# A change to a kernel

A Trainium2 kernel in raw Bass. Each change is traced through the code before it is run; then its result is given, and at the end why.

## The inputs

From the reference program:

~~~python
D_MODEL = 1024
BATCH = 1
SEQ = 1024
DEPTH = 2
DEC_BATCH = 8
DEC_SEQ = 4
PAST_LEN = 4096
PAGE_SIZE = 128
N_MIXERS = 2
N_ATTN_LAYERS = (DEPTH + 1) // 2
N_MLSTM_LAYERS = DEPTH // 2
N_META = 16
EPS = 1e-6
ATT_HEADS = 16
ATT_KV_HEADS = 4
ATT_GROUP = ATT_HEADS // ATT_KV_HEADS
ATT_HEAD_DIM = D_MODEL // ATT_HEADS
WINDOW = 128
ATT_BLOCK = 128
NUM_BUCKETS = 32
MAX_DISTANCE = 128
ML_HEADS = 4
ML_DK = (D_MODEL // 2) // ML_HEADS
ML_DV = D_MODEL // ML_HEADS
ML_CHUNK = 64
GATE_SOFTCAP = 15.0
D_FF = 4 * D_MODEL
kernel_name = "hybrid_swa_sink_mlstm_decoder_step"
~~~

The reference program's inputs, by name, type and shape:

~~~text
x_prompt: float32 [1, 1024, 1024]
x_sample: float32 [8, 4, 1024]
cache_k: float32 [1, 8, 128, 4, 64]
cache_v: float32 [1, 8, 128, 4, 64]
state_C: float32 [1, 8, 4, 128, 256]
state_n: float32 [1, 8, 4, 128]
state_m: float32 [1, 8, 4]
meta_tokens: float32 [16, 1024]
rel_table: float32 [32, 16]
norm_mix: float32 [2, 1024]
norm_mlp: float32 [2, 1024]
attn_w_qkv: float32 [1, 1024, 1536]
attn_q_norm: float32 [1, 64]
attn_k_norm: float32 [1, 64]
attn_sinks: float32 [1, 16]
attn_w_o: float32 [1, 1024, 1024]
mlstm_w_in: float32 [1, 1024, 3072]
mlstm_w_gate: float32 [1, 1024, 8]
mlstm_b_gate: float32 [1, 8]
mlstm_out_norm: float32 [1, 1024]
mlstm_w_out: float32 [1, 1024, 1024]
mlp_w_up: float32 [2, 1024, 4096]
mlp_w_down: float32 [2, 4096, 1024]
~~~

## The kernel

This version passes the check below. Parts that the changes do not touch are left out, as marked.

~~~python
from contextlib import ExitStack
import numpy as np
import concourse.bass as bass
from concourse import mybir
F32 = mybir.dt.float32
F32R = mybir.dt.float32r
ACT = mybir.ActivationFunctionType
ALU = mybir.AluOpType
AX = mybir.AxisListType.X
P = 128
D = 1024
KC = D // P
SEQ, META, NB, NS = 1024, 16, 8, 4
SAMPLE = NB * NS
BLK = 128
# ... lines 16 to 19 left out
TG = 358
TP = 3 * TG
# ... lines 22 to 57 left out
    for u0 in (U_MLP0, U_MLP1):
        if u0 <= u < u0 + 8 * SLICES:
            return (u - u0) % 8 >= 4
    return False
def shape_constants():
    c = {}
    c["ident"] = np.eye(P, dtype=np.float32)
    c["ones"] = np.ones((P, P), np.float32)
    two = np.zeros((P, P), np.float32)
    two[:HD, :HD] = 1.0
    two[HD:, HD:] = 1.0
    c["head_ones"] = two
    j, t = np.arange(P)[:, None], np.arange(P)[None, :]
    c["causal"] = np.where(j <= t, 0.0, NEG).astype(np.float32)
    js, ts = j[:SAMPLE], t[:, :SAMPLE]
    own = (js // NS == ts // NS) & (js <= ts)
    c["own_causal"] = np.zeros((P, SAMPLE), np.float32)
    c["own_causal"][:SAMPLE] = np.where(own, 0.0, NEG)
    c["pair"] = np.zeros((P, MH), np.float32)
    for h in range(MH):
        c["pair"][h, h] = c["pair"][32 + h, h] = 1.0
    return c
def bucket_constant():
    out = np.zeros((BUCKETS + 1, LINE), np.float32)
    exact = BUCKETS // 2
    for e in range(LINE):
        dist = 2 * BLK - 1 - e
        if 0 <= dist <= WIN:
            b = dist if dist < exact else exact + int(
                np.log(dist / exact) / np.log(MAX_DISTANCE / exact) * (BUCKETS - exact) + 1e-6)
            out[min(b, BUCKETS - 1), e] = 1.0
        else:
            out[BUCKETS, e] = NEG
    return out
def scan_constant():
    keep = np.ones((MH, TP), np.float32)
    keep[:, 0:SEQ:BLK] = 0.0
    keep[:, COL_S:COL_M:NS] = 0.0
    keep[:, COL_M] = 0.0
    return keep
CONST = shape_constants()
CONST_AT, _n = {}, 0
for _k, _v in CONST.items():
    CONST_AT[_k] = (_n, _n + _v.shape[1])
    _n += _v.shape[1]
CONST_COLS = _n
def build(nc, a, out, scratch):
    with ExitStack() as ctx:
        R0 = 16512
        R1 = R0 + 37024
        R2 = R1 + 34368
        R3 = R2 + 34368
        RAW = R3 + 34368
        WHI = RAW + 16384
        WLO = WHI + 16384
        R4 = WLO + 16384
        BUF = 4320
        RC = R4 + 4 * BUF
        def at(name, offset, shape, dt=F32):
            return nc.alloc_sbuf_tensor_at(name, shape, dt, offset=offset)
        x = at("x", R0, [P, KC, TP])
        x_tok = at("x_tok", R1, [P, TILES, D])
        h_hi = at("h_hi", R1, [P, KC, TP], F32R)
        h_lo = at("h_lo", R2, [P, KC, TP], F32R)
        act_hi = at("act_hi", R3, [P, 4, TP], F32R)
        act_lo = at("act_lo", R3 + 4 * TP * 4, [P, 4, TP], F32R)
        raw = at("raw", RAW, [P, 2, 2048])
# ... lines 125 to 130 stand in the diff
        relu_sq = at("relu_sq", R4 + 3 * BUF, [P, TP])
        head_rstd = at("head_rstd", R4 + 3 * BUF, [P, 3, TG])
        q = at("q", R3, [P, KC, TP])
        kn = at("kn", R0, [P, 2, TP])
        v_tok = at("v_tok", R0 + 8608, [P, TILES, KH * HD])
        bias = at("bias", R0 + 8608 + 9216, [P, QH, 2 * BLK])
        v_meta = at("v_meta", R0 + 8608 + 9216 + 16384, [META, KH * HD])
        vT = [at(f"vT{i}", R4 + i * BUF, [P, TP]) for i in range(2)]
        cst = at("cst", RC, [P, CONST_COLS])
        at_c = RC + (CONST_COLS * 4 + 31) // 32 * 32
        gains = at("gains", at_c, [P, 5, KC])
        qk_gain = at("qk_gain", at_c + 320, [P, 2])
        gain_rows = at("gain_rows", at_c + 352, [5 * KC, P])
        sinks = at("sinks", at_c + 160, [P, QH])
# ... lines 145 to 150 stand in the diff
        head_ones = cst[:, slice(*CONST_AT["head_ones"])]
        ps = ctx.enter_context(nc.psum_tensor("ps", [P, 8, 512], F32))
        def grp(ap):
            return ap.rearrange("p (g n) -> p g n", g=3)
        def grp1(ap):
            return ap[:, 0:COL_M].rearrange("p (g n) -> p g n", g=3)
        def rstd1(rows=slice(0, P)):
            return grp1(rstd[rows, :, :].rearrange("p g n -> p (g n)"))
        def sem(name):
            return ctx.enter_context(nc.semaphore(name))
        x_in = [sem(f"x_in{c}") for c in range(TILES)]
        ident_in, gains_in, const_in = sem("ident_in"), sem("gains_in"), sem("const_in")
        gains_t, gains_ready = sem("gains_t"), sem("gains_ready")
        xt_ready = sem("xt_ready")
        x_by_act, x_by_dve = sem("x_by_act"), sem("x_by_dve")
        raw_in = [sem("raw_in0"), sem("raw_in1")]
        w_hi_ready, w_lo_ready = sem("w_hi_ready"), sem("w_lo_ready")
        out_ready = sem("out_ready")
        out_free = sem("out_free")
        norm_sq, norm_acc, norm_summed = sem("norm_sq"), sem("norm_acc"), sem("norm_summed")
# ... lines 171 to 177 stand in the diff
        line_out = sem("line_out")
        cache_t, cache_c, stored = sem("cache_t"), sem("cache_c"), sem("stored")
        kv_out = sem("kv_out")
        raw_k8 = raw[:, :, :].rearrange("p s (k n) -> p s k n", k=8)
        raw_k4 = raw[:, :, :].rearrange("p s (k n) -> p s k n", k=4)
        raw_per = [16] * 2 + [64] * 4 + [64] * 4 + [16] * 200
        def raw_target(r):
            return sum(raw_per[r % 2:r + 1:2])
        def raw_unit(j, slot, down):
            if down:
                return raw_k4[:, slot, :, 256 * j:256 * j + 256]
            return raw_k8[:, slot, :, 128 * j:128 * j + 128]
        def unit_view(w, slot, down):
            return w[:, slot, :].rearrange("p (k n) -> p k n", k=4 if down else 8)
        def split_hi(act, slot, rslot, j, down, raw_wait, outs_wait):
            act.wait_ge(raw_in[rslot], raw_wait)
            if outs_wait is not None:
                act.wait_ge(out_ready, outs_wait)
            nc.scalar.activation(unit_view(w_hi, slot, down), raw_unit(j, rslot, down),
                                 ACT.Copy).then_inc(w_hi_ready, 1)
        def split_lo(dve, slot, rslot, j, down, hi_wait):
            dve.wait_ge(w_hi_ready, hi_wait)
            nc.vector.tensor_tensor(unit_view(w_lo, slot, down), raw_unit(j, rslot, down),
                                    unit_view(w_hi, slot, down).bitcast(F32), ALU.subtract
                                    ).then_inc(w_lo_ready, 1)
        def split_hi_static(act, u):
            if u < U_END:
                split_hi(act, u % 4, (u // 2) % 2, u % 2, is_down(u), raw_target(u // 2),
                         outs_through(u - 4) if u >= 4 else None)
        def split_lo_static(dve, u):
            if u < U_END:
                split_lo(dve, u % 4, (u // 2) % 2, u % 2, is_down(u), u + 1)
        def out_banks(n):
            return 3 * (n % 2)
        def chunk_mms(slot, k, kc, cols, bank, hi, lo, k_of, start, stop, w=TG):
            wh = w_hi[:, slot, :].rearrange("p (k n) -> p k n", k=kc)[:, k, cols]
            wl = w_lo[:, slot, :].rearrange("p (k n) -> p k n", k=kc)[:, k, cols]
            for g in range(3):
                o = ps[:, bank + g, 0:w]
                c = slice(g * w, g * w + w)
                nc.tensor.matmul(o, wh, hi[:, k_of, c], start=start, stop=False)
                nc.tensor.matmul(o, wh, lo[:, k_of, c], start=False, stop=False)
            for g in range(3):
                last = nc.tensor.matmul(ps[:, bank + g, 0:w], wl, hi[:, k_of, g * w:g * w + w],
                                        start=False, stop=stop)
            return last
        def w_block(w, slot, k, kc, cols):
            return w[:, slot, :].rearrange("p (k n) -> p k n", k=kc)[:, k, cols]
        def pass_hi(slot, k, kc, cols, bank, hi, start, width):
            for i, w in enumerate((w_hi, w_lo)):
                for g in range(3):
                    nc.tensor.matmul(ps[:, bank + g, 0:width], w_block(w, slot, k, kc, cols),
                                     hi[:, k, g * width:g * width + width], start=start and i == 0, stop=False)
        def pass_lo(slot, k, kc, cols, bank, lo, stop, width):
            for g in range(3):
                last = nc.tensor.matmul(ps[:, bank + g, 0:width], w_block(w_hi, slot, k, kc, cols),
                                        lo[:, k, g * width:g * width + width], start=False, stop=stop)
            return last
        def pe_unit(pe, u, n, hi, lo, sides=None, first_norm=None, side_at=(2, 4, 6), w=TG):
            pe.wait_ge(w_lo_ready, u + 1)
            if n >= 2:
                pe.wait_ge(out_free, n - 1)
            for k in range(KC):
                if first_norm is not None:
                    pe.wait_ge(norm_lo, KC * first_norm + k + 1)
                if sides and k in side_at:
                    sides(side_at.index(k))
                last = chunk_mms(u % 4, k, 8, slice(0, P), out_banks(n), hi, lo, k, k == 0, k == KC - 1, w)
            last.then_inc(out_ready, 1)
        def norm_cols(m):
            return slice(0, COL_M if m == 3 else TP)
        def norm_act(act, m, f, x, h_hi):
            t = norm_cols(m)
            nc.scalar.activation(h_hi[:, f, t], x[:, f, t], ACT.Copy,
# ... lines 252 to 254 left out
            nc.scalar.activation(sq[f % 2][:, t], x[:, f, t], ACT.Square).then_inc(norm_sq, 1)
        def norm_lo_dve(dve, m, f, x, h_hi, h_lo):
            dve.wait_ge(norm_hi, KC * m + f + 1)
            t = norm_cols(m)
            nc.vector.scalar_tensor_tensor(out=h_lo[:, f, t], in0=x[:, f, t], scalar=gains[:, gain_of[m], f:f + 1],
                                           in1=h_hi[:, f, t].bitcast(F32), op0=ALU.mult, op1=ALU.subtract
                                           ).then_inc(norm_lo, 1)
        def norm_acc_dve(dve, m, f):
# ... lines 263 to 265 left out
            first = sq[0] if f == 1 else acc
            t = norm_cols(m)
            nc.vector.tensor_tensor(acc[:, t], first[:, t], sq[f % 2][:, t], ALU.add).then_inc(norm_acc, 1)
        def norm_pe(pe, m, g):
# ... lines 270 to 272 left out
            w = TG1 if m == 3 else TG
            nc.tensor.matmul(ps[:, 6 + g % 2, 0:w], ones, acc[:, g * w:g * w + w], start=True, stop=True
                             ).then_inc(norm_summed, 1)
        def norm_rstd_act(act, m):
            r, w = (rstd1(), TG1) if m == 3 else (rstd[:, :, :], TG)
# ... lines 278 to 283 left out
        def times_rstd(dst, n, scale=1.0, rows=slice(0, P), w=TG):
            r = rstd[rows, :, :] if w == TG else rstd1(rows)
# ... lines 286 to 293 left out
                      (qk_gain[HD * half:HD * half + HD, 1:2], a["attn_k_norm"].rearrange("a d -> d a"))]
        for s in range(4):
            gp, ip = divmod(s, 2)
            small += [(sinks[:, 4 * s:4 * s + 4].rearrange("p (a b) -> p a b", a=2),
                       bass.AP(a["attn_sinks"].tensor, 8 * gp + 2 * ip, [[0, P], [4, 2], [1, 2]]))]
        def load_x(sp):
            for c in range(TILES):
                if c < NBLK:
                    sp.dma_start(x_tok[:, c, :], a["x_prompt"][0, c * P:c * P + P, :]).then_inc(x_in[c], 16)
                else:
                    sp.dma_start(x_tok[0:SAMPLE, c, :], a["x_sample"].rearrange("b s d -> (b s) d")
                                 ).then_inc(x_in[c], 16)
                    sp.dma_start(x_tok[SAMPLE:LAST, c, :], a["meta_tokens"]).then_inc(x_in[c], 16)
        def x_tile_wait(eng, c):
            eng.wait_ge(x_in[c], 16 if c < NBLK else 32)
        def load_pe(pe):
            pe.wait_ge(ident_in, 16)
            for c in range(TILES):
                x_tile_wait(pe, c)
                n = x_rows(c)
                for half in range(2):
                    i = 2 * c + half
                    if i >= 8:
                        pe.wait_ge((x_by_act, x_by_dve)[half], (i - 8) // 2 + 1)
                    for f in range(4):
                        last = nc.tensor.transpose(ps[:, i % 8, f * P:f * P + n],
                                                   x_tok[0:n, c, (4 * half + f) * P:(4 * half + f + 1) * P],
                                                   ident[0:n, 0:n])
                    last.then_inc(xt_ready, 1)
        def take_x(eng, c, half):
            n = x_rows(c)
            eng.wait_ge(xt_ready, 2 * c + half + 1)
            src = ps[:, (2 * c + half) % 8, :].rearrange("p (f n) -> p f n", f=4)[:, :, 0:n]
            return x[:, 4 * half:4 * half + 4, c * P:c * P + n], src
        def load_qkv(sp, r):
            w = a["attn_w_qkv"][0].rearrange("(k p) n -> p k n", p=P)
            if r >= 2:
                gp, i = (r - 2) // 2, 2 * (r % 2)
                dst = raw_k8[:, r % 2, :, :].rearrange("p k (c g d) -> p k c g d", c=2, g=2)
                for g in range(2):
                    for c in range(2):
                        c0 = gp * 512 + g * 256 + (i + c) * HD
                        sp.dma_start(dst[:, :, c, g, :], w[:, :, c0:c0 + HD]).then_inc(raw_in[r % 2], 16)
            else:
                c0 = 256 * (5 - r)
                sp.dma_start(raw_k8[:, r % 2, :, :], w[:, :, c0:c0 + 256]).then_inc(raw_in[r % 2], 16)
        def load_wo(sp, r):
            w = a["attn_w_o"][0].rearrange("(gp g i d) n -> gp g d i n", gp=2, g=2, i=4)
            c0 = 256 * (r - U_WO // 2)
            for gp in range(2):
                for g in range(2):
                    sp.dma_start(raw_k8[HD * g:HD * g + HD, r % 2, 4 * gp:4 * gp + 4, :],
                                 w[gp, g][:, :, c0:c0 + 256]).then_inc(raw_in[r % 2], 16)
        def load_cols(sp, w, r, c0):
            sp.dma_start(raw_k8[:, r % 2, :, :],
                         w.rearrange("(k p) n -> p k n", p=P)[:, :, c0:c0 + 256]).then_inc(raw_in[r % 2], 16)
        V_UNITS, K_UNITS = 2, 2
        def qk_dst(u):
            c = u - V_UNITS
            return kn[:, c, :] if c < K_UNITS else q[:, c - K_UNITS, :]
        def side_bank(s):
            return 6 + s % 2
        def qkv_side_pe(pe, u, g):
            s = 3 * u + g
            if s >= 2:
                t = s - 2
                pe.wait_ge(v_taken, t + 1) if t < 3 * V_UNITS else pe.wait_ge(qk_ln, t + 1 - 3 * V_UNITS)
# ... lines 361 to 369 stand in the diff
                for t in range(4 * g, min(4 * g + 4, TILES)):
                    n = x_rows(t)
                    last = nc.tensor.transpose(ps[0:n, side_bank(s), (t % 4) * P:(t % 4) * P + P],
                                               src[:, t * P:t * P + n], ident)
                last.then_inc(vt_ready, 1)
        def qkv_pe(pe):
            for u in range(12):
                if u == 0:
                    pe_unit(pe, u, u, h_hi, h_lo, first_norm=0)
                    for g in range(3):
# ... lines 380 to 386 stand in the diff
                act.wait_ge(qk_sum, s + 1)
                if u > V_UNITS:
                    act.wait_ge(qk_normed, s - 2)
                nc.scalar.activation(head_rstd[:, g, :], ps[:, side_bank(3 * u + g), 0:TG], ACT.Ln,
                                     scale=1.0 / HD, bias=eps[:, 0:1]).then_inc(qk_ln, 1)
                act.wait_ge(qk_ln, s + 1)
                nc.scalar.activation(head_rstd[:, g, :], head_rstd[:, g, :], ACT.Exp, scale=-0.5
                                     ).then_inc(qk_rstd, 1)
        def qkv_act(act):
            for u in range(12):
                split_hi_static(act, u + AHEAD)
                if u == 0:
# ... lines 399 to 411 stand in the diff
                if u >= V_UNITS:
                    gain = 1 if u < V_UNITS + K_UNITS else 0
                    dve.wait_ge(qk_rstd, 3 * (u - V_UNITS) + g + 1)
                    d = qk_dst(u)[:, g * TG:g * TG + TG]
                    nc.vector.scalar_tensor_tensor(out=d, in0=d, scalar=qk_gain[:, gain:gain + 1],
                                                   in1=head_rstd[:, g, :], op0=ALU.mult, op1=ALU.mult
                                                   ).then_inc(qk_normed, 1)
                else:
                    dve.wait_ge(vt_ready, 3 * u + g + 1)
                    if u == 0 and g == 0:
                        dve.wait_ge(x_saved, 16)
                        dve.wait_ge(norm_sq, KC)
                    n, tiles = (P, 4) if g < 2 else (LAST, 1)
                    nc.vector.tensor_copy(
                        v_tok[0:n, 4 * g:4 * g + tiles, u * P:(u + 1) * P],
                        ps[0:n, side_bank(3 * u + g), :].rearrange("p (t n) -> p t n", t=4)[:, 0:tiles, :]
                    ).then_inc(v_taken, 1)
        def qkv_dve(dve):
            for u in range(12):
                split_lo_static(dve, u + AHEAD)
                if u:
                    qkv_side_dve(dve, u - 1)
                dve.wait_ge(out_ready, u + 1)
# ... lines 435 to 440 stand in the diff
                for gp in range(2):
                    last = nc.tensor.transpose(ps[0:n, 6 + j, gp * P:gp * P + P], kn[:, gp, t * P:t * P + n], ident)
                last.then_inc(cache_t, 1)
        def caches_dve(dve):
            for j, (t, n) in enumerate(cache_src):
                dve.wait_ge(cache_t, j + 1)
                nc.vector.tensor_copy(tokout[j][0:n, :], ps[0:n, 6 + j, 0:256]).then_inc(cache_c, 1)
        def caches_v(sp):
            for i in range(2):
                src = a["cache_k" if i == 0 else "cache_v"][0]
                sp.dma_start(out[4 + i][0][:, 0:WIN - NS, :, :], src[:, NS:WIN, :, :]).then_inc(kv_out, 16)
            sp.wait_ge(v_taken, 6)
            sp.dma_start(out[3][0, 0].rearrange("s h d -> s (h d)"), v_tok[:, NBLK - 1, :]).then_inc(kv_out, 16)
            for b in range(NB):
                sp.dma_start(out[5][0, b, WIN - NS:WIN].rearrange("s h d -> s (h d)"),
                               v_tok[NS * b:NS * b + NS, NBLK, :]).then_inc(kv_out, 16)
        def caches_k(sp):
            sp.wait_ge(cache_c, 2)
            sp.dma_start(out[2][0, 0].rearrange("s h d -> s (h d)"), tokout[0][:, :]).then_inc(kv_out, 16)
            for b in range(NB):
                sp.dma_start(out[4][0, b, WIN - NS:WIN].rearrange("s h d -> s (h d)"),
                               tokout[1][NS * b:NS * b + NS, :]).then_inc(kv_out, 16)
        rel_ext = at("rel_ext", R4 + 2 * BUF, [BUCKETS + 1, QH])
        bucket = at("bucket", R4 + 2 * BUF + 64, [BUCKETS + 1, LINE])
        line = at("line", R0 + 35232, [QH, LINE])
        s_bias = at("s_bias", R1, [P, WIN + NS])
        line_in, line_mm, line_c = sem("line_in"), sem("line_mm"), sem("line_c")
        bias_in = sem("bias_in")
        rel_one = sem("rel_one")
        def bias_pool(pool):
            pool.dma_start(bucket[:, :], a["buckets"]).then_inc(line_in, 16)
            pool.dma_start(rel_ext[0:BUCKETS, :], a["rel_table"]).then_inc(line_in, 16)
        def line_src(base, dims):
            return bass.AP(scratch["line"].tensor, base, dims)
        def line_write(sp):
            sp.wait_ge(line_c, 1)
            sp.dma_start(scratch["line"][:, :, :], line[:, :].unsqueeze(1).to_broadcast([QH, BLK, LINE])
                         ).then_inc(line_out, 16)
        def bias_read(sp):
            sp.wait_ge(line_out, 16)
            sp.wait_ge(x_saved, 16)
            sp.wait_ge(norm_lo, KC)
            sp.wait_ge(norm_sq, KC)
            for s in range(4):
                gp, ip = divmod(s, 2)
                for par in range(2):
                    sp.dma_start(bias[:, 4 * s + 2 * par:4 * s + 2 * par + 2, :],
                                   line_src((8 * gp + 4 * par + 2 * ip) * BLK * LINE + BLK - 1,
                                            [[LINE - 1, P], [BLK * LINE, 2], [1, 2 * BLK]])
                                   ).then_inc(bias_in, 16)
        NG = 4 * TILES
        P_BUFS = 4
        LAG = 3
        prob = [at(f"prob{i}", R4 + i * 4096 if i < 3 else R1 + 29216, [P, 4, 2 * BLK]) for i in range(P_BUFS)]
        probT = at("probT", R4 + 3 * 4096, [P, 4, 2, BLK])
        at_s = at_c + 352 + 2048
        stat = at("stat", at_s, [P, P_BUFS, 5, 4])
        esink = at("esink", at_s + 320, [P, P_BUFS, 4])
        o_hi = at("o_hi", R3, [P, KC, TP], F32R)
        o_lo = at("o_lo", R2, [P, KC, TP], F32R)
        s_done, s_taken, max_done = sem("s_done"), sem("s_taken"), sem("max_done")
        negm_done, logit_done, exp_done = sem("negm_done"), sem("logit_done"), sem("exp_done")
        den_done, rden_done, prob_ready = sem("den_done"), sem("rden_done"), sem("prob_ready")
        t_done, pT_ready, pv_done = sem("t_done"), sem("pT_ready"), sem("pv_done")
        o_hi_done, o_taken, vmeta_done = sem("o_hi_done"), sem("o_taken"), sem("vmeta_done")
        def p_buf(n):
            return (n + P_BUFS - 1) % P_BUFS
        def block_of(n):
            step, b = divmod(n, TILES)
            if b == 0:
                return (COL_M, META), (0, None, 0), BLK, BLK + META, step
            col = BLK * (b - 1)
            if b == 1:
                return (col, BLK), (COL_M, None, META), BLK - META, 2 * BLK, step
            return (col, BLK), (col - BLK, b - 2, BLK), 0, 2 * BLK, step
        def att_scores_pe(pe, n):
            (qc, nq), (pc, _, npk), k0, k1, step = block_of(n)
            gp, ip = divmod(step, 2)
            if n >= 2:
                pe.wait_ge(s_taken, n - 1)
            for par in range(2):
                rows = slice(HD * par, HD * par + HD)
                bank = 2 * (n % 2) + par
                for i in range(2):
                    lhsT = q[rows, 4 * gp + 2 * ip + i, qc:qc + nq]
                    o = ps[0:nq, bank, 2 * BLK * i:2 * BLK * i + 2 * BLK]
                    if npk == BLK:
                        last = nc.tensor.matmul(o, lhsT, kn[rows, gp, pc:pc + 2 * BLK], start=True, stop=True)
                    else:
                        if npk:
                            nc.tensor.matmul(o[:, k0:BLK], lhsT, kn[rows, gp, pc:pc + npk],
                                             start=True, stop=True)
                        last = nc.tensor.matmul(o[:, BLK:k1], lhsT, kn[rows, gp, qc:qc + nq],
                                                start=True, stop=True)
            last.then_inc(s_done, 1)
        def att_transpose_pe(pe, n):
            (qc, nq), (pc, _, npk), k0, k1, step = block_of(n)
            pe.wait_ge(prob_ready, n + 1)
            if n >= 1:
                pe.wait_ge(pT_ready, n)
            for k in range(4):
                bank = 4 + k // 2
                for part, (c0, nk) in enumerate(((k0, npk), (BLK, nq))):
                    if nk:
                        o = ps[0:nk, bank, (k % 2) * 2 * BLK + part * BLK:][:, 0:nq]
                        last = nc.tensor.transpose(o, prob[p_buf(n)][0:nq, k, c0:c0 + nk],
                                                   ident[0:nq, 0:nq])
            last.then_inc(t_done, 1)
        def att_values_pe(pe, n):
            (qc, nq), (pc, pt, npk), k0, k1, step = block_of(n)
            b = n % TILES
            gp, ip = divmod(step, 2)
            pe.wait_ge(pT_ready, n + 1)
            if n >= 2:
                pe.wait_ge(o_taken, n - 1)
            for par in range(2):
                cols = slice((2 * gp + par) * HD, (2 * gp + par) * HD + HD)
                for i in range(2):
                    k = 2 * par + i
                    o = ps[HD * par:HD * par + HD, 6 + n % 2, BLK * i:BLK * i + nq]
                    if npk:
                        v = v_tok[:, pt, cols] if pt is not None else v_meta[:, cols]
                        nc.tensor.matmul(o, v, probT[0:npk, k, 0, 0:nq], start=True, stop=False)
                    v = v_tok[:, b - 1, cols] if b else v_meta[:, cols]
                    last = nc.tensor.matmul(o, v, probT[0:nq, k, 1, 0:nq], start=npk == 0, stop=True)
            last.then_inc(pv_done, 1)
        def att_pe(pe):
            pe.wait_ge(vmeta_done, 1)
            pe.wait_ge(v_taken, 6)
            for n in range(NG + LAG):
                if n == 2:
                    for g in range(3):
                        qkv_side_pe(pe, 11, g)
                if n == LAG:
                    pe.wait_ge(qk_ln, 30)
                if n >= LAG:
                    att_transpose_pe(pe, n - LAG)
                if n < NG:
                    att_scores_pe(pe, n)
                if n >= LAG:
                    att_values_pe(pe, n - LAG)
        def att_softmax_dve(dve, n):
            (qc, nq), (pc, _, npk), k0, k1, step = block_of(n)
            b3 = p_buf(n)
            st = stat[0:nq, b3, :, :]
            dve.wait_ge(s_done, n + 1)
            if n >= P_BUFS:
                dve.wait_ge(t_done, n - P_BUFS + 1)
            elif n == 1:
                dve.wait_ge(qk_sum, 27)
            elif n == 2:
                dve.wait_ge(qk_sum, 30)
            src = ps[0:nq, 2 * (n % 2):2 * (n % 2) + 2, :].rearrange("p b (i s) -> p (b i) s", i=2)
            pr = prob[b3][0:nq, :, k0:k1]
            nc.vector.scalar_tensor_tensor(out=pr, in0=src[:, :, k0:k1], scalar=HD ** -0.5,
                                           in1=bias[0:nq, 4 * step:4 * step + 4, k0:k1],
                                           op0=ALU.mult, op1=ALU.add).then_inc(s_taken, 1)
            dve.wait_ge(s_taken, n + 1)
            nc.vector.tensor_reduce(st[:, 0, :], pr, AX, ALU.max).then_inc(max_done, 1)
            dve.wait_ge(max_done, n + 1)
            nc.vector.scalar_tensor_tensor(out=st[:, 1, :], in0=st[:, 0, :], scalar=-1.0,
                                           in1=nsinks[0:nq, 4 * step:4 * step + 4],
                                           op0=ALU.mult, op1=ALU.min).then_inc(negm_done, 1)
            dve.wait_ge(negm_done, n + 1)
            nc.vector.tensor_tensor(st[:, 2, :], sinks[0:nq, 4 * step:4 * step + 4], st[:, 1, :], ALU.add
                                    ).then_inc(logit_done, 1)
        def att_exp_act(act, n):
            (qc, nq), (pc, _, npk), k0, k1, step = block_of(n)
            b3 = p_buf(n)
            st = stat[0:nq, b3, :, :]
            act.wait_ge(logit_done, n + 1)
            for k in range(4):
                pr = prob[b3][0:nq, k, k0:k1]
                nc.scalar.activation(pr, pr, ACT.Exp, bias=st[:, 1, k:k + 1], accum_out=st[:, 3, k:k + 1])
            nc.scalar.activation(esink[0:nq, b3, :], st[:, 2, :], ACT.Exp).then_inc(exp_done, 1)
        def att_den_dve(dve, n):
            nq = block_of(n)[0][1]
            b3 = p_buf(n)
            st = stat[0:nq, b3, :, :]
            dve.wait_ge(exp_done, n + 1)
            nc.vector.tensor_tensor(st[:, 3, :], st[:, 3, :], esink[0:nq, b3, :], ALU.add).then_inc(den_done, 1)
            dve.wait_ge(den_done, n + 1)
            nc.vector.reciprocal(st[:, 4, :], st[:, 3, :]).then_inc(rden_done, 1)
        def att_scale_pool(pool, n):
            (qc, nq), (pc, _, npk), k0, k1, step = block_of(n)
            b3 = p_buf(n)
            pool.wait_ge(rden_done, n + 1)
            pr = prob[b3][0:nq, :, k0:k1]
            nc.gpsimd.tensor_tensor(pr, pr, stat[0:nq, b3, 4, :].unsqueeze(2).to_broadcast([nq, 4, k1 - k0]),
                                    ALU.mult).then_inc(prob_ready, 1)
        def att_pT_act(act, n):
            (qc, nq), (pc, _, npk), k0, k1, step = block_of(n)
            act.wait_ge(t_done, n + 1)
            if n >= 1:
                act.wait_ge(pv_done, n)
            else:
                act.wait_ge(qk_normed, 30)
            src = ps[:, 4:6, :].rearrange("p b (i c s) -> p (b i) c s", i=2, c=2)
            if npk == BLK:
                nc.scalar.activation(probT[:, :, :, :], src, ACT.Copy).then_inc(pT_ready, 1)
            else:
                if npk:
                    nc.scalar.activation(probT[0:npk, :, 0, 0:nq], src[0:npk, :, 0, 0:nq], ACT.Copy)
                nc.scalar.activation(probT[0:nq, :, 1, 0:nq], src[0:nq, :, 1, 0:nq], ACT.Copy
                                     ).then_inc(pT_ready, 1)
        def o_views(n):
            (qc, nq), _, _, _, step = block_of(n)
            gp, ip = divmod(step, 2)
            c = 4 * gp + 2 * ip
            src = ps[:, 6 + n % 2, 0:2 * BLK].rearrange("p (i s) -> p i s", i=2)[:, :, 0:nq]
            return src, o_hi[:, c:c + 2, qc:qc + nq], o_lo[:, c:c + 2, qc:qc + nq]
        def att_o_act(act, n):
            src, hi, lo = o_views(n)
            act.wait_ge(pv_done, n + 1)
            nc.scalar.activation(hi, src, ACT.Copy).then_inc(o_hi_done, 1)
        def att_o_dve(dve, n):
            src, hi, lo = o_views(n)
            dve.wait_ge(o_hi_done, n + 1)
            nc.vector.tensor_tensor(lo, src, hi.bitcast(F32), ALU.subtract).then_inc(o_taken, 1)
        def att_act(act):
            for n in range(NG + LAG):
# ... lines 662 to 683 left out
        k_raw = at("k_raw", R1 + 544, [P, NB, KH * HD])
        kcT = at("kcT", R1 + 544 + 8192, [P, 2, NB, WIN])
        v_c = at("v_c", R1 + 544 + 16384, [P, NB, KH * HD])
        q_big = at("q_big", R1 + 544 + 24576, [P, 2, NB, 2 * P // NS])
        sb_new = at("sb_new", R4, [P, 4, SK])
        s_prob = at("s_prob", R4 + 2560, [P, 4, SK])
        pcT = at("pcT", R4 + 5120, [P, 4, P])
        pnT = at("pnT", R4 + 5120 + 2048, [SAMPLE, 4, P])
# ... lines 692 to 694 left out
        s_stat = at("s_stat", R4 + 5120 + 4096 + 32, [P, 6, 4])
# ... lines 696 to 724 left out
        def sample_dve2(dve):
# ... lines 726 to 774 left out
            for gp in range(2):
                src, hi, lo = sample_o(gp)
                inc(nc.vector.tensor_tensor(lo, src, hi.bitcast(F32), ALU.subtract))
# ... lines 778 to 783 left out
        def sample_act(act):
# ... lines 785 to 790 left out
            nc.scalar.activation(pcT[:, :, :], ps[:, 6, :].rearrange("p (t r) -> p t r", t=4), ACT.Copy
                                 ).then_inc(sa_steps, 1)
            act.wait_ge(sp_steps, 7)
            for gp in range(2):
                src, hi, lo = sample_o(gp)
                last = nc.scalar.activation(hi, src, ACT.Copy)
# ... lines 797 to 834 left out
        def add_x_dve(dve, n, f, x, m):
            dve.wait_ge(out_ready, n + 1)
            view, w = (grp1, TG1) if m == 3 else (grp, TG)
# ... lines 838 to 892 left out
        def mlp_cols(layer):
            return (slice(0, TP), TG, grp) if layer == 0 else (slice(0, COL_M), TG1, grp1)
        def mlp_slice_act(act, layer, u0, n0, i, prefetch=8, norm=None):
            ups = 4 * SLICES * layer
            t, _, _ = mlp_cols(layer)
            for j in range(8):
                if j < prefetch:
                    mlp_split_hi(act, u0, n0, i, j)
                if j < 4:
                    act.wait_ge(out_free, i * 12 + (n0 + j + 1))
                    nc.scalar.activation(act_hi[:, j, t], relu[j % 2][:, t], ACT.Square).then_inc(up_done, 1)
                elif norm:
# ... lines 905 to 909 left out
        def mlp_slice_dve(dve, layer, u0, n0, i, x, prefetch=8, norm=None):
# ... lines 911 to 913 left out
            for j in range(8):
                if j < prefetch:
                    mlp_split_lo(dve, u0, i, j)
                if j < 4:
# ... lines 918 to 930 left out
                    nc.vector.tensor_tensor(act_lo[:, j, t], relu_sq[:, t], act_hi[:, j, t].bitcast(F32),
                                            ALU.subtract).then_inc(act_split, 1)
# ... lines 933 to 970 left out
        t_i, t_f, b_row, jump, m_rel, m_abs, m_prev, keep = (
            at(nm, R0 + i * ROWB, [MH, TP]) for i, nm in enumerate(
# ... lines 973 to 977 left out
        wg_lo = at("wg_lo", at_c + 352, [P, KC, 64 + MH], F32R)
        rows_u = at("rows_u", R4, [P, TP])
        rows_m = at("rows_m", R4 + BUF, [P, TP])
        stage = at("stage", R4 + 3 * BUF, [P, TP])
        qk = at("qk", R3, [P, KC, TP])
        v = at("v", R0, [P, TILES, MH, VH])
        c0 = at("c0", R0, [P, NB, MH, VH])
        og = at("og", R1, [P, KC, TP])
        y_hi = at("y_hi", R3, [P, KC, TP], F32R)
        y_lo = at("y_lo", R1, [P, KC, TP], F32R)
        x2 = at("x2", R2, [P, KC, TP])
        h_hi2 = at("h_hi2", R0, [P, KC, TP], F32R)
        h_lo2 = at("h_lo2", R1, [P, KC, TP], F32R)
# ... lines 991 to 999 left out
        colv = at("colv", at_c + 352, [P, TILES, 2 * MH])
        mlast = at("mlast", at_c + 352 + 288, [P, MH])
        wk0 = at("wk0", at_c + 352 + 320, [P, MH])
        a_sb = at("a_sb", at_c + 352 + 352, [P, 2, MH])
        yst = at("yst", at_c + 352 + 384, [P, 5, MH])
# ... lines 1005 to 1042 left out
        def gates_pe(pe):
# ... lines 1044 to 1046 left out
            for k in range(KC):
# ... lines 1048 to 1050 left out
                for g in range(3):
                    o = ps[0:64 + MH, out_banks(n) + g, 0:TG]
                    c = slice(g * TG, g * TG + TG)
# ... lines 1054 to 1068 left out
        def gates_dve(dve):
# ... lines 1070 to 1073 left out
            nc.vector.tensor_tensor(grp(t_i[:, :]), ps[0:MH, out_banks(N_IN):out_banks(N_IN) + 3, 0:TG],
                                    rstd[0:MH, :, :], ALU.mult).then_inc(gate_dve, 1)
            nc.vector.tensor_tensor(grp(t_f[:, :]), ps[64:64 + MH, out_banks(N_IN):out_banks(N_IN) + 3, 0:TG],
                                    rstd[64:64 + MH, :, :], ALU.mult).then_inc(out_free, 1)
        def gates_dve2(dve):
# ... lines 1079 to 1093 left out
            do(nc.vector.tensor_tensor_scan(b_row[:, 0:T], keep[:, 0:T], t_f[:, 0:T], 0.0, ALU.mult, ALU.subtract))
            u = rows_u[0:MH, 0:T]
            do(nc.vector.scalar_tensor_tensor(out=u, in0=t_i[:, 0:T], scalar=CAP, in1=b_row[:, 0:T],
                                              op0=ALU.mult, op1=ALU.subtract))
# ... lines 1098 to 1114 left out
            do(nc.vector.tensor_tensor(m_prev[:, 0:T], m_prev[:, 0:T], m_rel[:, 0:T], ALU.subtract))
# ... lines 1116 to 1128 left out
        def rows_to_hbm(pool):
            pool.wait_ge(gate_act, 4)
            pool.dma_start(line_src(0, [[TP, MH], [1, T]]), rows_m[32:32 + MH, 0:T]).then_inc(rows_out, 16)
            pool.dma_start(line_src(MH * TP, [[TP, MH], [1, T]]), rows_m[64:64 + MH, 0:T]).then_inc(rows_out, 16)
        def mlast_load(sp):
            sp.wait_ge(rows_out, 32)
            sp.wait_ge(out_ready, N_IN + 1)
            sp.dma_start(mlast[SAMPLE:LAST, :].unsqueeze(2), line_src(T - 1, [[0, META], [TP, MH], [1, 1]]),
                         allow_slow_non_contiguous=True).then_inc(mlast_in, 16)
        def bc_load(sp, c):
# ... lines 1139 to 1141 left out
            sp.dma_start(bc[:, (c + 1) % 2, :, :], line_src(BLK * (c - 1), [[0, P], [TP, 2 * MH], [1, BLK]])
# ... lines 1143 to 1164 left out
        def in_side_pe(pe, vc, g):
# ... lines 1166 to 1171 left out
            for t in range(4 * g, min(4 * g + 4, TILES)):
                n = x_rows(t)
                last = nc.tensor.transpose(ps[0:n, side_bank(s), (t % 4) * P:(t % 4) * P + P],
                                           stage[:, t * P:t * P + n], ident)
            last.then_inc(vt2_ready, 1)
        def in_pe(pe):
            for c in range(24):
# ... lines 1179 to 1183 left out
                pe_unit(pe, U_IN + c, N_IN + 1 + c, h_hi, h_lo, sides, w=TG if c < 16 else TG1)
        def in_side_dve(dve, vc):
# ... lines 1186 to 1191 left out
            for g in range(3):
                dve.wait_ge(vt2_ready, 3 * vc + g + 1)
                n, tiles = (P, 4) if g < 2 else (LAST, 1)
                nc.vector.tensor_copy(
                    v[0:n, 4 * g:4 * g + tiles, vc // 2, P * (vc % 2):P * (vc % 2) + P],
                    ps[0:n, side_bank(3 * vc + g), :].rearrange("p (t n) -> p t n", t=4)[:, 0:tiles, :]
# ... lines 1198 to 1212 left out
        def in_dve(dve):
            for c in range(24):
# ... lines 1215 to 1225 left out
                elif c < 16:
# ... lines 1227 to 1282 left out
        def first_keys_pe(pe, g):
            if g == 0:
                keys_pe(pe, 0)
            elif g == 1:
# ... lines 1287 to 1402 left out
        def y_lo_dve(dve, c):
            cs = slice(BLK * (c - 1), BLK * c)
            dve.wait_ge(yhi_ready, c)
            nc.vector.tensor_tensor(y_lo[:, :, cs], y_g[:, :, :], y_hi[:, :, cs].bitcast(F32), ALU.subtract
# ... lines 1407 to 1437 left out
        def squares_act(act, c):
# ... lines 1439 to 1441 left out
            for h in range(MH):
                act.wait_ge(num_ready, 4 * (c - 1) + h + 1)
                nc.scalar.activation(y_tok[:, h, :], ps[:, h, 0:DV], ACT.Square, scale=DV ** -0.5,
                                     accum_out=yst[:, 2, h:h + 1])
            nc.scalar.activation(yst[:, 0, :], ps[:, 0:MH, DV], ACT.Square).then_inc(sq_ready, 1)
# ... lines 1447 to 1451 left out
        def y_tok_act(act, c):
            act.wait_ge(r_ready, c)
            for h in range(MH):
                last = nc.scalar.activation(y_tok[:, h, :], ps[:, h, 0:DV], ACT.Copy, scale=yst[:, 4, h:h + 1])
            last.then_inc(ytok_ready, 1)
        def y_hi_act(act, c):
            act.wait_ge(y_ready, c)
            nc.scalar.activation(y_hi[:, :, BLK * (c - 1):BLK * c], y_g[:, :, :], ACT.Copy).then_inc(yhi_ready, 1)
# ... lines 1460 to 1533 left out
        s_den = at("s_den", at_c + 352 + 480, [SAMPLE, 4, MH])
# ... lines 1535 to 1567 left out
        def s_dve(dve):
# ... lines 1569 to 1573 left out
            for b in range(NB + 1):
# ... lines 1575 to 1599 left out
                if b == 6:
                    dve.wait_ge(sm_act, 5)
                    inc(nc.vector.tensor_tensor(y_lo[:, :, SC], y_f[:, :, :], y_hi[:, :, SC].bitcast(F32),
                                                ALU.subtract))
# ... lines 1604 to 1620 left out
        def s_act(act):
# ... lines 1622 to 1624 left out
            for h in range(MH):
                last = nc.scalar.activation(y_sq[:, h, :], y_s[:, h, :], ACT.Square, scale=DV ** -0.5,
# ... lines 1627 to 1633 left out
            nc.scalar.activation(y_hi[:, :, SC], y_f[:, :, :], ACT.Copy).then_inc(sm_act, 1)
# ... lines 1635 to 1732 left out
        def _(act):
            act.preload_act_table_set("natural_log_exp_and_others")
            act.dma_start(cst[:, :], a["const"]).then_inc(ident_in, 16)
# ... lines 1736 to 1740 left out
            for c in range(TILES):
                o, i = take_x(act, c, 0)
                nc.scalar.activation(o, i, ACT.Copy).then_inc(x_by_act, 1)
# ... lines 1744 to 1756 left out
            for dst, src in wg_cols:
                last = nc.scalar.activation(wg_hi[:, :, dst], wg_raw[:, :, src], ACT.Copy)
# ... lines 1759 to 1773 left out
            for i in range(0, 2 * TILES, 2):
                o, src = y_take(act, i)
                nc.scalar.activation(o, src, ACT.Copy).then_inc(y_act, 1)
        @block.vector
        def _(dve):
            nc.vector.memset(eps[:, :], EPS)
            nc.vector.memset(x[:, :, T:TP], 0.0)
# ... lines 1781 to 1802 left out
            nc.vector.memset(o_hi[:, :, T:TP].bitcast(F32), 0.0)
            nc.vector.memset(o_lo[:, :, T:TP].bitcast(F32), 0.0)
# ... lines 1805 to 1809 left out
            for dst, src in wg_cols:
                last = nc.vector.tensor_tensor(wg_lo[:, :, dst], wg_raw[:, :, src], wg_hi[:, :, dst].bitcast(F32),
                                               ALU.subtract)
# ... lines 1813 to 1867 left out
_SCRATCH = {"x0": [P, KC, TP], "x1": [P, KC, TP], "og": [P, KC, TP], "line": [QH, BLK, LINE]}
# ... lines 1869 to 1888 left out
~~~

## The check

Each version is built for the chip and then run in the instruction-level simulator with its race detector on. The run must end, and the outputs must be finite and agree with the reference within bounds. A version can fail by a data race, a semaphore race, a deadlock, NaN or inf, wrong values, a read of memory that it has not written, or a refusal by the build. The simulator fills memory that was never written with NaN and refuses most reads of bytes that still belong to an earlier tile.

## Change 1, to the kernel above

~~~diff
--- before.py
+++ after.py
@@ -125,6 +125,9 @@
         w_hi = at("w_hi", WHI, [P, 4, 1024], F32R)
         w_lo = at("w_lo", WLO, [P, 4, 1024], F32R)
         sq = [at(f"sq{i}", R4 + i * BUF, [P, TP]) for i in range(2)]
+        hsq_hi = at("hsq_hi", R4, [P, TP], F32R)
+        hsq_f = at("hsq_f", R4 + BUF, [P, TP])
+        hsq_lo = at("hsq_lo", R4 + BUF, [P, TP], F32R)
         relu = [at(f"relu{i}", R4 + i * BUF, [P, TP]) for i in range(2)]
         rstd = at("rstd", R4 + 2 * BUF, [P, 3, TG])
         acc = at("acc", R4 + 3 * BUF, [P, TP])
@@ -145,6 +148,7 @@
         nsinks = at("nsinks", at_c + 224, [P, QH])
         eps = at("eps", at_c + 288, [P, 1])
         tokout = [at(f"tokout{i}", at_c + 352 + i * 1024, [P, 256]) for i in range(2)]
+        head_ones_r = at("head_ones_r", at_c + 352 + 1024, [P, P], F32R)
         gain_of = (0, 2, 1, 3)
         ident = cst[:, slice(*CONST_AT["ident"])]
         ones = cst[:, slice(*CONST_AT["ones"])]
@@ -171,7 +175,7 @@
         norm_ln, norm_rstd = sem("norm_ln"), sem("norm_rstd")
         norm_hi, norm_lo = sem("norm_hi"), sem("norm_lo")
         x_saved, x1_saved, x_back = sem("x_saved"), sem("x1_saved"), sem("x_back")
-        head_sq = sem("head_sq")
+        head_sq, head_lo = sem("head_sq"), sem("head_lo")
         qk_sum, qk_ln, qk_rstd, qk_normed = sem("qk_sum"), sem("qk_ln"), sem("qk_rstd"), sem("qk_normed")
         vt_ready, v_taken = sem("vt_ready"), sem("v_taken")
         up_done, act_split, sq_done = sem("up_done"), sem("act_split"), sem("sq_done")
@@ -361,9 +365,11 @@
             elif s == 0:
                 pe.wait_ge(norm_ln, 3)
             if u >= V_UNITS:
-                pe.wait_ge(head_sq, u - V_UNITS + 1)
-                nc.tensor.matmul(ps[:, side_bank(s), 0:TG], head_ones, sq[u % 2][:, g * TG:g * TG + TG],
-                                 start=True, stop=True).then_inc(qk_sum, 1)
+                pe.wait_ge(head_lo, u - V_UNITS + 1)
+                o = ps[:, side_bank(s), 0:TG]
+                nc.tensor.matmul(o, head_ones_r[:, :], hsq_hi[:, g * TG:g * TG + TG], start=True, stop=False)
+                nc.tensor.matmul(o, head_ones_r[:, :], hsq_lo[:, g * TG:g * TG + TG], start=False, stop=True
+                                 ).then_inc(qk_sum, 1)
             else:
                 pe.wait_ge(out_free, u + 1)
                 src = vT[u]
@@ -380,7 +386,7 @@
                         norm_pe(pe, 0, g)
                 else:
                     pe_unit(pe, u, u, h_hi, h_lo, lambda g, u=u: qkv_side_pe(pe, u - 1, g),
-                            side_at=(2, 4, 6) if u > 1 else (5, 6, 7))
+                            side_at=(2, 4, 6) if u == 2 else (5, 6, 7) if u == 1 else (4, 5, 6))
         def qkv_side_act(act, u):
             for g in range(3):
                 s = 3 * (u - V_UNITS) + g
@@ -399,13 +405,16 @@
                     norm_rstd_act(act, 0)
                 elif u > V_UNITS:
                     qkv_side_act(act, u - 1)
+                if u == V_UNITS:
+                    act.wait_ge(ident_in, 16)
+                    nc.scalar.activation(head_ones_r[:, :], head_ones, ACT.Copy)
+                    act.wait_ge(vt_ready, 3 * V_UNITS)
                 if u >= V_UNITS:
                     act.wait_ge(out_free, u + 1)
-                    if u < 2 * V_UNITS:
-                        act.wait_ge(vt_ready, 3 * (u - V_UNITS) + 3)
-                    else:
-                        act.wait_ge(qk_sum, 3 * (u - V_UNITS - 1))
-                    nc.scalar.activation(sq[u % 2][:, :], qk_dst(u), ACT.Square).then_inc(head_sq, 1)
+                    if u > V_UNITS:
+                        act.wait_ge(qk_sum, 3 * (u - V_UNITS))
+                    nc.scalar.activation(hsq_f[:, :], qk_dst(u), ACT.Square)
+                    nc.scalar.activation(hsq_hi[:, :], qk_dst(u), ACT.Square).then_inc(head_sq, 1)
             qkv_side_act(act, 11)
         def qkv_side_dve(dve, u):
             for g in range(3):
@@ -435,6 +444,10 @@
                 if u == 0:
                     dve.wait_ge(norm_rstd, 1)
                 times_rstd(grp(qk_dst(u) if u >= V_UNITS else vT[u][:, :]), u)
+                if u >= V_UNITS:
+                    dve.wait_ge(head_sq, u - V_UNITS + 1)
+                    nc.vector.tensor_tensor(hsq_lo[:, :], hsq_f[:, :], hsq_hi[:, :].bitcast(F32), ALU.subtract
+                                            ).then_inc(head_lo, 1)
         cache_src = [(NBLK - 1, BLK), (NBLK, SAMPLE)]
         def caches_pe(pe):
             for j, (t, n) in enumerate(cache_src):
~~~

### Trace

1. Diff, in order.
   - New views: `hsq_hi` at R4, `hsq_f` and `hsq_lo` both at R4+BUF, 4296 bytes per partition each.
   - `head_ones_r` at at_c+1376, 512 bytes, F32R.
   - New semaphore `head_lo`.
   - `qkv_side_pe`: waits on `head_lo`, then runs two F32R matmuls (hi, lo) into `side_bank(s)`, with `qk_sum` on the second.
   - `qkv_pe`: `side_at` becomes (2,4,6) for u==2, (5,6,7) for u==1, (4,5,6) after that.
   - `qkv_act`: fills `head_ones_r` at u==2, waits `vt_ready` 6, from u=3 waits `qk_sum` 3*(u-2), then writes `hsq_f` and `hsq_hi` with `head_sq` on the second.
   - `qkv_dve`: after `times_rstd`, waits `head_sq`, subtracts into `hsq_lo`, increments `head_lo`.

2. Writers and readers of `head_ones_r`. ACT copies `head_ones` after `ident_in` 16, the DMA that fills all of `cst`. The copy sits ahead of the two squares of u=2 on ACT, a strict FIFO queue, and `head_sq` rides on the last of them. DVE waits `head_sq` 1, increments `head_lo`, and PE waits `head_lo` 1. The operand is therefore written, under its F32R name, before the first matmul. `gain_rows` covers at_c+352 to at_c+864 and does not overlap.

3. `tokout[1]` starts at at_c+352+1024, the same address as `head_ones_r`. Could `caches_dve` overwrite it before unit 11's matmuls? `caches_pe` contains no wait and uses banks 6 and 7, as do `qkv_side_pe(pe, 11, g)` and the values matmuls, none of which waits on `cache_c`. That points to a place after attention, but the call site is left out and no finding rests on it.

4. Matmul group. The hi matmul has `start=True, stop=False` and the lo has `start=False, stop=True`, same bank, columns 0:358, adjacent on PE. The Trainium skill's PSUM page says that the first clears the written bits and a later one adds where they are set, so the sum is hi+lo. 358 columns fit one bank. Both operands are F32R and both were written through F32R views.

5. In-place subtract: `hsq_lo` and `hsq_f` have identical bytes, and the DVE reads and writes the same element positions, with no shifted overlap. `hsq_hi` is read through `bitcast(F32)`. Values: x² minus its rounded part, as intended.

6. First trip, u=2. DVE: `out_ready` 3, `times_rstd` into kn[:,0,:] frees the bank (`out_free` 3), then `head_sq` 1. ACT: `vt_ready` 6, `out_free` 3, squares. `vt_ready` 6 comes from sides of unit 1 inside PE unit 2 at k=2,4,6. Those transposes read `vT[1]` at R4+BUF, so overwriting both vT buffers is ordered. They need `out_free` 2 and `v_taken`, produced by DVE before it blocks on `out_ready` 3, except v_taken for unit 1. Side s=5 waits `v_taken` 4; s=5 is unit 1 g=2, and DVE side 1 g=0 runs in DVE iteration 2 before `out_ready` 3. No cycle.

7. Middle trip, u=6. ACT waits `qk_sum` 12, meaning units 2 to 5 are summed. Side 5 runs inside PE unit 6 before its `out_ready` increment, and needs `head_lo` 4, given by DVE in iteration 5 after ACT iteration 5. Neither waits on PE unit 6. The overwrite of `hsq_*` by ACT follows PE's reads through `qk_sum` 12, and DVE's reads through `head_lo`. Closed within the loop.

8. Last trip, u=11. ACT waits `qk_sum` 27, then writes `hsq_f` and `hsq_hi`; DVE writes `hsq_lo`, `head_lo` 10. The matmuls of unit 11 are not in `qkv_pe`; they run in `att_pe` at `if n == 2:`, after scores 0 and 1. So `hsq_hi` at R4 stays live into attention. Who else writes R4?

9. `prob[0]` is at R4, 4096 bytes; `prob[1]` at R4+4096. With `p_buf(n) = (n + 3) % 4`, n=0 uses `prob[3]` at R1+29216, n=1 uses `prob[0]`, n=2 uses `prob[1]`. The guards in `att_softmax_dve` are unchanged: `elif n == 1: dve.wait_ge(qk_sum, 27)` and `elif n == 2: dve.wait_ge(qk_sum, 30)`.

10. Before the change, unit 10 squared into sq[0] at R4 and unit 11 into sq[1] at R4+BUF. The value 27 (units 2 to 10) freed R4, and 30 freed R4+BUF. Now unit 11's high part is in R4 as well. Unit 11's three hi matmuls read `hsq_hi[:, g*358:...]`, bytes 0 to 4295 of R4, and the second matmul of each pair gives `qk_sum` 28, 29, 30.

11. Does anything else hold DVE back? Softmax n=1 waits `s_done` 2, given by PE just before the n==2 side matmuls, and `qk_sum` 27, already reached. Its `scalar_tensor_tensor` then writes `prob[0][0:128, :, k0:k1]`, with k0=112 and k1=256, inside R4 to R4+4096. In parallel PE issues the three pairs for unit 11. `s_done` 2 precedes the reads, so it orders nothing. The `qkv_side_dve` call for unit 11 is in left-out lines. Placed ahead of softmax 1, its `qk_rstd` wait would order the write; but then the printed waits on 27 and 30 would be idle, while their values fit the buffer rotation exactly. The printed guard does not cover the new read.

12. For n=2, `prob[1]` spans R4+4096 to R4+8191, over the tail of `hsq_hi` and `hsq_f/lo`; `qk_sum` 30 covers that. `prob[2]` comes later. Only n=1 is exposed.

13. Forecast: deadlock, dtype and the in-place subtract all close. The fault met first is the unordered pair of DVE's write of `prob[0]` for block 1 against PE's reads of `hsq_hi` for unit 11. It should be reported as a data race before any value comparison; damaged q norms would be its numeric effect.

Verdict before the run: it fails with a data race (chance of passing: 8 in 100).

### Result

The version failed with a data race.

~~~text
RaceCondition: Single-core race (core 0)
WRITE(prob0_90) without proper synchronization with prior op READ(hsq_hi_60) which is PE instruction #1026, but this WRITE is only synchronized with PE instructions through #1025.
Prior Instruction I-5334 :  PE Matmult wait:S[head_lo]>=10 out=[dt.float32@ps_set+3584:[[4096, 128], [1, 358]]] in=[dt.float32r@hsq_hi_60_set:[[1074, 128], [1, 358]], dt.float32r@head_ones_r_85_set:[[128, 128], [1, 128]]] start_tensor_calc=True stop_tensor_calc=False tile_size=(128, 128) tile_position=(0, 0) 
Current Instruction I-2349 : DVE TensorScalarPtr wait:S[qk_sum]>=27 out=[dt.float32@prob0_90_set+112:[[1024, 128], [256, 4], [1, 144]]] in=[dt.float32@ps_set+1136:[[4096, 128], [256, 4], [1, 144]], 0.125, dt.float32@bias_72_set+112:[[4096, 128], [256, 4], [1, 144]]] op0=AluOpType.mult reverse0=False op1=AluOpType.add reverse1=False apply_transpose=False is_tensor_scalar_addr=False is_scalar_tensor_tensor=True is_tensor_tensor_scan=False negate_second_output=False  update:S[s_taken]++1
~~~

## Trying a fix

Step 11 found this fault: the DVE write of `prob0_90` waits only for `qk_sum` 27, while PE instruction #1026, gated by `head_lo` 10, reads `hsq_hi_60` for unit 11. Block 1 needs `qk_sum` 30, covering all three groups' reads.

~~~diff
--- before.py
+++ after.py
@@ -601,5 +601,5 @@
                 dve.wait_ge(t_done, n - P_BUFS + 1)
             elif n == 1:
-                dve.wait_ge(qk_sum, 27)
+                dve.wait_ge(qk_sum, 30)
             elif n == 2:
                 dve.wait_ge(qk_sum, 30)
~~~

Count 30 follows unit 11's last matmul pair, so every read of `hsq_hi` precedes the write of `prob[0]`. The new risk is a cycle, but PE issues those pairs before scores 2, its first wait on `s_taken`, and their `qk_ln` waits reach only 28, which ACT gives with `qk_normed` 25 from unit 10. The left-out call order and the address shared with `tokout[1]` leave some doubt. Chance of passing: 88 in 100.

The patched version passed the check.

The run confirms that `qk_sum` 30 before block 1's write removes the race and that the new wait forms no cycle; the patched version was not run on a chip. It cures the fault: 30 is the first count behind the g=2 matmuls, whose reads also overlap `prob[0]`. It gives up the overlap of block 1's softmax with unit 11's matmuls. The wait at `elif n == 2:` is now redundant, and no other printed place needs mending.

## Why change 1 failed

A wait covers only reads that come at or before the increment it awaits. This follows from the code and the message.

Before the change, `sq[u % 2]` put unit 11's squares at R4+BUF. The wait on 27 was therefore enough for `prob[0]`, and 30 was enough for `prob[1]`. With the high part of each unit at R4, block 1 needs the later count too.

A chip would be exposed as well: the Trainium skill's architecture page calls unsynchronised access by independent engines a real hazard. The failing version was not run there.

The trace in hindsight. Steps 8 to 11 decided it, and they hold.

Step 6 has a slip. It says that `v_taken` is produced before DVE blocks on `out_ready` 3 "except v_taken for unit 1". In `qkv_dve`, `qkv_side_dve(dve, u - 1)` at u=2 precedes that wait, so unit 1's `v_taken` 4 to 6 come before it as well. The step's own next sentence shows this for g=0, and its conclusion of no cycle stands.

Step 11 left open the place of the `qkv_side_dve` call for unit 11; the message settles that nothing there orders the write. Step 3 leaned towards a call site in left-out lines; the patched version keeps that `tokout[1]` overlap and passes.

To carry over. When a change turns alternating scratch buffers into fixed ones, recompute every later semaphore threshold that released the old slots, especially where the last unit's reads are issued in a later phase that reuses the same bytes.
